# A change to a kernel

A Trainium2 kernel in Tile for eight cores. Each change is traced through the code before it is run; then its result is given, and at the end why.

## The inputs

From the reference program:

~~~python
D_MODEL = 1024
BATCH = 1
SEQ = 1024
DEPTH = 2
GRID_W = 64
CTX_LEN = 256
N_HEADS = 8
N_KV_HEADS = 2
HEAD_DIM = D_MODEL // N_HEADS
Q_PER_KV = N_HEADS // N_KV_HEADS
ROPE_THETA = 10000.0
Q_BLOCK = 128
CONV_WIDTH = D_MODEL // 2
CONV_TAPS = 3
SGU_WIDTH = D_MODEL // 2
SGU_GROUPS = 8
SGU_GROUP_DIM = SGU_WIDTH // SGU_GROUPS
CHUNK = 128
MIX_IN = 3 * CONV_WIDTH + 2 * SGU_WIDTH
MIX_OUT = CONV_WIDTH + SGU_WIDTH
FFN_HIDDEN = -(-8 * D_MODEL // (3 * 256)) * 256
ALPHA = (2.0 * DEPTH) ** 0.25
BETA = (8.0 * DEPTH) ** -0.25
N_EVEN = (DEPTH + 1) // 2
N_ODD = DEPTH // 2
LN_EPS = 1e-5
RMS_EPS = 1e-6
kernel_name = "hybrid_conv_sgu_gqa_prefix_deepnorm"
_drawn_inputs = setup_float32
def setup_float32(seed: int = 0) -> dict:
    key = jax.random.key(0)
    ks = jax.random.split(key, 21)
    f32 = jnp.float32
    nrm = lambda k, shape, s: jax.random.normal(k, shape, f32) * s
    D = D_MODEL
    return {
        "x": nrm(ks[0], (BATCH, SEQ, D), 1.0),
        "c": nrm(ks[1], (BATCH, D), 1.0),
        "ctx": nrm(ks[2], (BATCH, CTX_LEN, D), 1.0),
        "c_ctx": nrm(ks[3], (D,), 1.0),
        "ada_w": nrm(ks[4], (DEPTH, D, 6 * D), 0.5 * D ** -0.5),
        "ada_b": nrm(ks[5], (DEPTH, 6 * D), 0.01),
        "ln_g": 1.0 + nrm(ks[6], (DEPTH, 2, D), 0.05),
        "ln_b": nrm(ks[7], (DEPTH, 2, D), 0.01),
        "ffn_w_in": nrm(ks[8], (DEPTH, D, 2 * FFN_HIDDEN), D ** -0.5),
        "ffn_w_out": nrm(ks[9], (DEPTH, FFN_HIDDEN, D), BETA * FFN_HIDDEN ** -0.5),
        "mix_w_in": nrm(ks[10], (N_EVEN, D, MIX_IN), D ** -0.5),
        "conv_w": nrm(ks[11], (N_EVEN, CONV_TAPS, CONV_WIDTH), CONV_TAPS ** -0.5),
        "sgu_ln_g": 1.0 + nrm(ks[12], (N_EVEN, SGU_WIDTH), 0.05),
        "sgu_ln_b": nrm(ks[13], (N_EVEN, SGU_WIDTH), 0.01),
        "sgu_w": nrm(ks[14], (N_EVEN, SGU_GROUPS, CHUNK, CHUNK), CHUNK ** -0.5),
        "sgu_b": 1.0 + nrm(ks[15], (N_EVEN, SGU_GROUPS, CHUNK), 0.01),
        "mix_w_out": nrm(ks[16], (N_EVEN, MIX_OUT, D), BETA * MIX_OUT ** -0.5),
        "attn_w_qkv": nrm(ks[17], (N_ODD, D, (N_HEADS + 2 * N_KV_HEADS) * HEAD_DIM), D ** -0.5),
        "q_norm_g": 1.0 + nrm(ks[18], (N_ODD, HEAD_DIM), 0.05),
        "k_norm_g": 1.0 + nrm(ks[19], (N_ODD, HEAD_DIM), 0.05),
        "attn_w_out": nrm(ks[20], (N_ODD, N_HEADS * HEAD_DIM, D), BETA * (N_HEADS * HEAD_DIM) ** -0.5),
    }
def setup_float32(seed=0):
    import zlib
    import numpy as np
    out = dict(_drawn_inputs(seed))
    spreads = {}
    factors = {'ctx': 8.0,
     'c_ctx': 8.0,
     'ada_b': 8.0,
     'ln_b': 2.796,
     'sgu_ln_g': 8.0,
     'sgu_ln_b': 8.0,
     'sgu_b': 8.0,
     'q_norm_g': 8.0,
     'k_norm_g': 8.0}
    for name, (base, spread) in spreads.items():
        noise = np.random.default_rng([zlib.crc32(name.encode()), seed]).standard_normal(out[name].shape)
        drawn = base * np.exp(spread * noise) if base else spread * noise
        out[name] = __import__('jax').numpy.asarray(drawn.astype(out[name].dtype))
    for name, factor in factors.items():
        out[name] = (out[name] * factor).astype(out[name].dtype)
    return out
def setup_inputs():
    return {k: jnp.asarray(v).astype(jnp.bfloat16) for k, v in setup_float32(0).items()}
~~~

## The kernel

This version passes the check below. Parts that the changes do not touch are left out, as marked.

~~~python
import numpy as np
import ml_dtypes
from concourse import mybir, bass
from concourse.libnrt import PhysicalAddress, logical_to_physical_core_id
DBG = False
BF = mybir.dt.bfloat16
F32 = mybir.dt.float32
I32 = mybir.dt.int32
ALU = mybir.AluOpType
ACTF = mybir.ActivationFunctionType
AX = mybir.AxisListType
ALPHA = (2.0 * 2) ** 0.25
H2 = ALPHA / 2
EPS_LN = 1e-5
EPS_RMS = 1e-6
D = 1024
HID = 1408
NM = 11
SAME_DIE = [True] * 4 + [False] * 4
def input_shard_spec():
    return {
        "ffn_w_out": (None, "hbm", None),
        "attn_w_out": (None, "hbm", None),
        "sgu_w": (None, "hbm", None, None),
        "sgu_b": (None, "hbm", None),
        "conv_w": (None, None, "hbm"),
        "sgu_ln_g": (None, "hbm"),
        "sgu_ln_b": (None, "hbm"),
    }
# ... lines 30 to 43 left out
def kernel(tc, ins, outs):
    nc = tc.nc
    out = outs[0]
    V, A, G, T = nc.vector, nc.scalar, nc.gpsimd, nc.tensor
# ... lines 48 to 67 left out
    def dump(name, ap):
        if DBG:
            d = nc.dram_tensor("dbg_" + name, list(ap.shape), ap.dtype)
            nc.sync.dma_start(out=d[tuple(slice(None) for _ in ap.shape)], in_=ap)
    from contextlib import ExitStack
    with ExitStack() as es:
        cp = es.enter_context(tc.sbuf_pool(name="cp", bufs=1))
        wp = es.enter_context(tc.sbuf_pool(name="wp", bufs=1))
        ap_ = es.enter_context(tc.sbuf_pool(name="acts", bufs=1))
        tp = es.enter_context(tc.sbuf_pool(name="tmp", bufs=2))
        psa = es.enter_context(tc.psum_pool(name="psa", bufs=3))
        pb_stack = ExitStack()
        pstate = {"b": pb_stack.enter_context(tc.psum_pool(name="psb0", bufs=5)), "n": 0}
        def psum(shape, dt=F32, name="ps"):
            if pstate["b"] is None:
                return psa.tile(shape, dt, name=name, tag="ps")
            pstate["n"] += 1
            pool = psa if (pstate["n"] * 3) % 8 < 3 else pstate["b"]
            return pool.tile(shape, dt, name=name, tag="ps")
        SYNC = mybir.DependencyInfo(mybir.DependencyClass.Sync, mybir.DependencyReason.DATA)
        bulk = []
        def wload(dst, src, after=None, depth=3):
            d = nc.sync.dma_start(out=dst, in_=src)
            if len(bulk) >= depth:
                tc.add_manual_dep(d.ins, bulk[-depth].ins.name, SYNC, reason="pace bulk loads")
            if after is not None:
                tc.add_manual_dep(d.ins, after.ins.name, SYNC, reason="hold a load back")
            bulk.append(d)
        cvec = cp.tile([128, 2, 8], BF, name="cvec")
        nc.scalar.dma_start(out=cvec[:, 0, :], in_=ins["c"][0, :].rearrange("(p k) -> p k", k=8))
        nc.scalar.dma_start(out=cvec[:, 1, :], in_=ins["c_ctx"][:].rearrange("(p k) -> p k", k=8))
        idn = cp.tile([128, 128], BF, name="idn")
        nc.scalar.dma_start(out=idn[:], in_=idn_d[:, :])
        warm = cp.tile([128, 1], F32, name="warm")
        V.memset(warm[:], 0.0)
        A.activation(out=warm[:], in_=warm[:], func=ACTF.Silu)
        adaw = [wp.tile([128, 8, 256], BF, name="adaw0", tag="ada0"),
                wp.tile([128, 8, 512], BF, name="adaw1", tag="ada1"),
                None]
        atag = ["ada0", "ada1", "wB"]
        acols = [(0, 0, 256), (0, 2048, 512), (1, 0, 768)]
        adab = [cp.tile([1, 256], BF, name="adab0"), cp.tile([1, 512], BF, name="adab1"), cp.tile([1, 768], BF, name="adab2")]
        def load_ada(i, parts):
            l, c0, n = acols[i]
            if adaw[i] is None:
                adaw[i] = wp.tile([128, 8, n], BF, name=f"adaw{i}", tag=atag[i])
            src = ins["ada_w"][l, :, bass.ds(pid * n + c0, n)].rearrange("(p k) n -> p k n", k=8)
            for q in range(parts):
                k0, k1 = q * 8 // parts, (q + 1) * 8 // parts
                wload(adaw[i][:, k0:k1, :], src[:, k0:k1, :])
            nc.sync.dma_start(out=adab[i][:], in_=ins["ada_b"][l:l + 1, bass.ds(pid * n + c0, n)])
        load_ada(0, 2)
        big = ap_.tile([128, 4 * D], BF, name="big")
        xt = big[:].rearrange("p (a d) -> p a d", a=4)
        nc.sync.dma_start(out=xt[:, 0:2, :], in_=ins["x"][0, bass.ds(g * 256, 256), :].rearrange("(a p) d -> p a d", p=128))
        nc.sync.dma_start(out=xt[0:64, 2, :], in_=ins["ctx"][0, bass.ds(g * 64, 64), :])
        nc.sync.dma_start(out=xt[64:128, 2, :], in_=ins["ctx"][0, bass.ds(go * 64, 64), :])
        mw = ins["mix_w_in"]
        wv = wp.tile([128, 8, 512], BF, name="wv", tag="wA")
        wmix = wp.tile([128, 4, 8, 256], BF, name="wmix", tag="wB")
        wload(wv[:, :, 0:256], mw[0, :, bass.ds(j * 256 + 2048, 256)].rearrange("(k p) n -> p k n", p=128), depth=8)
        sT = cp.tile([128, 2, 8], BF, name="sT")
        A.activation(out=sT[:], in_=cvec[:], func=ACTF.Silu)
        nc.sync.dma_start(out=xt[0:1, 3, :], in_=ins["x"][0, bass.ds(((g * 256 + 1023) & 1023).with_bounds(min_val=0, max_val=1023), 1), :])
        nc.sync.dma_start(out=xt[1:2, 3, :], in_=ins["x"][0, bass.ds(((g * 256 + 256) & 1023).with_bounds(min_val=0, max_val=1023), 1), :])
        nc.sync.dma_start(out=xt[2:3, 3, :], in_=ins["ctx"][0, bass.ds(((g * 64 + 255) & 255).with_bounds(min_val=0, max_val=255), 1), :])
        nc.sync.dma_start(out=xt[3:4, 3, :], in_=ins["ctx"][0, bass.ds(((g * 64 + 64) & 255).with_bounds(min_val=0, max_val=255), 1), :])
        vecs = cp.tile([72, 128], BF, name="vecs")
        sw = cp.tile([128, 4, 128], BF, name="sw")
        swc = cp.tile([64, 4, 128], BF, name="swc")
        sb = cp.tile([1, 4, 128], BF, name="sb")
        sbc = cp.tile([1, 4, 64], BF, name="sbc")
        sgb = cp.tile([128, 2, 256], BF, name="sgb")
        mask = cp.tile([128, 4], F32, name="mask")
        perm = cp.tile([128, 128], BF, name="perm")
        rope = cp.tile([128, 2, 256], BF, name="rope")
        def small(dst, src):
            nc.sync.dma_start(out=dst, in_=src)
        def small_loads1():
            small(vecs[0:32, :], ins["ln_g"][:, :, :].rearrange("l i (k p) -> (l i k) p", p=128))
            small(vecs[32:64, :], ins["ln_b"][:, :, :].rearrange("l i (k p) -> (l i k) p", p=128))
            small(vecs[64:70, :], ins["conv_w"][0, :, :].rearrange("t (m p) -> (t m) p", p=128))
            small(vecs[70:71, :], ins["q_norm_g"][0:1, :])
            small(vecs[71:72, :], ins["k_norm_g"][0:1, :])
        def small_loads2():
            small(sgb[:, 0, :], ins["sgu_ln_g"][0, :].partition_broadcast(128))
            small(sgb[:, 1, :], ins["sgu_ln_b"][0, :].partition_broadcast(128))
            small(mask[:], mask_d[bass.ds(pid * 128, 128), :])
            small(sw[:], ins["sgu_w"][0].rearrange("g p q -> p g q"))
            small(sb[:], ins["sgu_b"][0:1, :, :])
            small(swc[:, :, 0:64], ins["sgu_w"][0, :, bass.ds(hf * 64, 64), bass.ds(hf * 64, 64)].rearrange("g p q -> p g q"))
            small(swc[:, :, 64:128], ins["sgu_w"][0, :, bass.ds(hf * 64, 64), bass.ds(hfo * 64, 64)].rearrange("g p q -> p g q"))
            small(sbc[:], ins["sgu_b"][0:1, :, bass.ds(hf * 64, 64)])
        wmo = wp.tile([128, 4, D], BF, name="wmo", tag="wC")
        CG = [(0, 4), (4, 4), (8, 3)]
        def load_ffn_in(l, ci, after=None):
            m0, n = CG[ci]
            w = wp.tile([128, 2, 8, n * 128], BF, name=f"fin{l}_{ci}", tag=f"fin{ci}")
            for gu in range(2):
                src = ins["ffn_w_in"][l, :, bass.ds(j * HID + gu * 2 * HID + m0 * 128, n * 128)].rearrange("(k p) n -> p k n", p=128)
                for k0 in (0, 4):
                    wload(w[:, gu, k0:k0 + 4, :], src[:, k0:k0 + 4, :], after=after)
            return w
        def load_ffn_out(l, after=None):
            wo = []
            for ci, (k0, n) in enumerate(((0, 6), (6, 5))):
                w = wp.tile([128, n, D], BF, name=f"fout{l}_{ci}", tag=f"fout{ci}")
                for q in range(0, n, 2):
                    q1 = min(q + 2, n)
                    wload(w[:, q:q1, :], ins["ffn_w_out"][l, (k0 + q) * 128:(k0 + q1) * 128, :].rearrange("(k p) n -> p k n", p=128), after=after)
                wo.append(w)
            return wo
        ones = cp.tile([128, 128], BF, name="ones")
        G.memset(ones[:], 1.0)
        onef = cp.tile([128, 128], BF, name="onef")
        G.memset(onef[:], 1.0)
        epsr = cp.tile([128, 1], F32, name="epsr")
        G.memset(epsr[:], EPS_RMS)
        lsc = cp.tile([128, 1], F32, name="lsc")
        G.memset(lsc[:], float(-0.5 * np.log(128.0)))
        TS = [128, 192]
        rcv = [[ap_.tile([128, 8, TS[s]], BF, name=f"rcv{b}_{s}") for s in range(2)] for b in range(2)] * 2
        mrow = [cp.tile([16, 2 * n], BF, name=f"mrow{i}") for i, (_, _, n) in enumerate(acols)]
        kl = ap_.tile([128, 4, 256], BF, name="kl")
        kc = ap_.tile([128, 4, 64], BF, name="kc")
        vl = ap_.tile([128, 4, 2, 128], BF, name="vl")
        vc = ap_.tile([128, 2, 128], BF, name="vc")
        fin = ap_.tile([128, 8, D], BF, name="fin", tag="fin")
# ... lines 196 to 198 left out
        with tc.collective(replica_groups=[list(range(8))], shared_outs=shared, sems=22) as cc:
            S = list(cc.sems)
            gath_sem, kv_sem, fin_sem = S[0:3], S[3], S[4:6]
            ex_sem = S[6:22]
            mods = [cp.tile([128, 48, 2], F32, name=f"mods{l}") for l in range(2)]
            def ada_send(i):
                l, c0, n = acols[i]
                mine = cp.tile([2, 2, n], BF, name=f"mine{i}", tag="mine")
                for h0 in range(0, n, 512):
                    w = min(512, n - h0)
                    p = psum([2, w], name="adaps")
                    for k in range(8):
                        T.matmul(out=p[:], lhsT=sT[:, :, k], rhs=adaw[i][:, k, h0:h0 + w], start=(k == 0), stop=False)
                    T.matmul(out=p[:], lhsT=ones[0:1, 0:2], rhs=adab[i][:, h0:h0 + w], start=False, stop=True)
                    last = V.tensor_copy(out=mine[:, 0, h0:h0 + w], in_=p[:])
                    V.tensor_tensor(out=mine[:, 1, h0:h0 + w], in0=p[:], in1=mine[:, 0, h0:h0 + w], op=ALU.subtract)
                cc.remote_dma_broadcast_einops(mrow[i][:], mine[:].rearrange("p a n -> p (a n)"), remote_sem=gath_sem[i], repeat="R p f -> S (R p) f")
                cc.wait_inc(gath_sem[i], 16, acquire=[mrow[i][:]])
                return last
            def ada_recv(i):
                l, c0, n = acols[i]
                nt = n // 128
                t0 = c0 // 128
                p = psum([128, nt, 8, 2], name="modps")
                for t in range(nt):
                    pt = p[:, t].rearrange("p r k -> p (r k)")
                    T.matmul(out=pt, lhsT=mrow[i][:, t * 128:(t + 1) * 128], rhs=idn[0:16, 0:16], start=True, stop=False)
                    T.matmul(out=pt, lhsT=mrow[i][:, n + t * 128:n + (t + 1) * 128], rhs=idn[0:16, 0:16], start=False, stop=True)
                V.tensor_copy(out=mods[l][:, t0:t0 + 8 * nt, :].rearrange("p (r t) k -> p t r k", t=nt), in_=p[:])
# ... lines 228 to 241 left out
            XW = 388
            xT = finf[:, 0:8 * XW].rearrange("p (k t) -> p k t", k=8)
            hT = finf[:, 8 * XW:16 * XW].rearrange("p (k t) -> p k t", k=8)
            for a in range(4):
                p = psum([128, 8, 128], BF, name="xps")
                w = 4 if a == 3 else 128
                for k in range(8):
                    T.transpose(out=p[:, k, 0:w], in_=xt[0:w, a, k * 128:(k + 1) * 128], identity=idn[0:w, 0:w])
                if a < 2:
                    (A.copy if a else V.tensor_copy)(out=xT[:, :, 1 + a * 128:129 + a * 128], in_=p[:])
                elif a == 2:
                    V.tensor_copy(out=xT[:, :, 259:323], in_=p[:, :, 0:64])
                    A.copy(out=xT[:, :, 324:388], in_=p[:, :, 64:128])
                else:
                    V.tensor_copy(out=xT[:, :, 0:1], in_=p[:, :, 0:1])
                    V.tensor_copy(out=xT[:, :, 257:259], in_=p[:, :, 1:3])
                    V.tensor_copy(out=xT[:, :, 323:324], in_=p[:, :, 3:4])
            ada_recv(0)
            sc1 = cp.tile([128, 8, 2], F32, name="sc1")
            V.tensor_scalar(out=sc1[:], in0=mods[0][:, 8:16, :], scalar1=1.0, scalar2=None, op0=ALU.add)
            for k in range(8):
                V.tensor_scalar(out=hT[:, k, 0:258], in0=xT[:, k, 0:258], scalar1=sc1[:, k, 0:1], scalar2=mods[0][:, k, 0:1], op0=ALU.mult, op1=ALU.add)
            for k in range(8):
                if k < 4:
                    V.tensor_scalar(out=hT[:, k, 258:388], in0=xT[:, k, 258:388], scalar1=sc1[:, k, 1:2], scalar2=mods[0][:, k, 1:2], op0=ALU.mult, op1=ALU.add)
                else:
                    A.activation(out=hT[:, k, 258:388], in_=xT[:, k, 258:388], func=ACTF.Identity, scale=sc1[:, k, 1:2], bias=mods[0][:, k, 1:2])
            ax = [ap_.tile([128, 8, TS[s]], BF, name=f"ax{s}", tag=f"axn{s}") for s in range(2)]
            G.tensor_scalar(out=ax[0][:], in0=xT[:, :, 1:129], scalar1=H2, scalar2=None, op0=ALU.mult)
            G.tensor_scalar(out=ax[1][:, :, 0:128], in0=xT[:, :, 129:257], scalar1=H2, scalar2=None, op0=ALU.mult)
            G.tensor_scalar(out=ax[1][:, :, 128:192], in0=xT[:, :, 259:323], scalar1=H2, scalar2=None, op0=ALU.mult)
            dump("hT", hT)
            pv = psum([128, 72], BF, name="vecps")
            T.transpose(out=pv[:], in_=vecs[:], identity=idn[0:72, 0:72])
            vecT = cp.tile([128, 72], F32, name="vecT")
            V.tensor_copy(out=vecT[:], in_=pv[:])
            lng = lambda l, i: vecT[:, (l * 2 + i) * 8:(l * 2 + i) * 8 + 8]
            lnb = lambda l, i: vecT[:, 32 + (l * 2 + i) * 8:32 + (l * 2 + i) * 8 + 8]
            cw = lambda t, m: vecT[:, 64 + 2 * t + m:65 + 2 * t + m]
            qg, kg = vecT[:, 70:71], vecT[:, 71:72]
            ga = cp.tile([128, 32], F32, name="ga")
            ba = cp.tile([128, 32], F32, name="ba")
            G.tensor_scalar(out=ga[:], in0=vecT[:, 0:32], scalar1=H2, scalar2=None, op0=ALU.mult)
            G.tensor_scalar(out=ba[:], in0=vecT[:, 32:64], scalar1=H2, scalar2=None, op0=ALU.mult)
            swT = cp.tile([128, 4, 128], BF, name="swT")
            p = psum([128, 4, 128], BF, name="swps")
            for i in range(4):
                T.transpose(out=p[:, i, :], in_=sw[:, i, :], identity=idn[:])
            V.tensor_copy(out=swT[:], in_=p[:])
            swcT = cp.tile([128, 4, 64], BF, name="swcT")
            p = psum([128, 4, 64], BF, name="swps2")
            for i in range(4):
                T.transpose(out=p[:, i, :], in_=swc[:, i, :], identity=idn[0:64, 0:64])
            V.tensor_copy(out=swcT[:], in_=p[:])
            def vtile(k, a):
                if a < 2:
                    return hT[:, k, 1 + a * 128:129 + a * 128]
                return vcx[:, k, :]
            vcx = finf[:, 16 * XW:16 * XW + 1024].rearrange("p (k t) -> p k t", k=8)
            G.tensor_copy(out=vcx[:, :, 0:64], in_=hT[:, :, 259:323])
            G.tensor_copy(out=vcx[:, :, 64:128], in_=hT[:, :, 324:388])
            vst = cp.tile([128, 3, 6], F32, name="vst")
            vmv = cp.tile([128, 3, 2], F32, name="vmv")
            vg = [ap_.tile([128, 512], F32, name=f"vg{a}", tag=t) for a, t in enumerate(("h0", "h1", "snd0"))]
            for a in range(3):
                p = psum([128, 512], name="vps")
                for k in range(8):
                    T.matmul(out=p[:], lhsT=vtile(k, a), rhs=wv[:, k, :], start=(k == 0), stop=(k == 7))
                A.activation(out=vg[a][:], in_=p[:], func=ACTF.Gelu)
                V.bn_stats(out=vst[:, a, :], in_=vg[a][:])
                V.bn_aggr(out=vmv[:, a, :], in_=vst[:, a, :])
            def rsqrt_small(y, v, n, nm):
                hv_ = tp.tile([128, n], F32, name=nm + "h", tag="rs_h")
                t_ = tp.tile([128, n], F32, name=nm + "t", tag="rs_t")
                V.tensor_scalar(out=y.bitcast(I32), in0=v.bitcast(I32), scalar1=-0.5, scalar2=1597463007.0, op0=ALU.mult, op1=ALU.add)
                V.tensor_scalar(out=hv_[:], in0=v, scalar1=-0.5, scalar2=None, op0=ALU.mult)
                for _ in range(2):
                    for i in range(n):
                        V.scalar_tensor_tensor(out=t_[:, i:i + 1], in0=y[:, i:i + 1], scalar=hv_[:, i:i + 1], in1=y[:, i:i + 1], op0=ALU.mult, op1=ALU.mult)
                    V.scalar_tensor_tensor(out=y, in0=t_[:], scalar=1.5, in1=y, op0=ALU.add, op1=ALU.mult)
            vve = cp.tile([128, 3], F32, name="vve")
            vrs = cp.tile([128, 3], F32, name="vrs")
            V.tensor_scalar(out=vve[:], in0=vmv[:, :, 1], scalar1=EPS_LN, scalar2=None, op0=ALU.add)
            rsqrt_small(vrs[:], vve[:], 3, "vr")
            vn = finf[:, 16 * XW + 1024:16 * XW + 1792].rearrange("p (k t) -> p k t", k=3)
            for a in range(3):
                V.tensor_scalar(out=vg[a][:, 0:256], in0=vg[a][:, 0:256], scalar1=vmv[:, a, 0:1], scalar2=vrs[:, a:a + 1], op0=ALU.subtract, op1=ALU.mult)
                V.tensor_tensor(out=vg[a][:, 0:256], in0=vg[a][:, 0:256], in1=sgb[:, 0, :], op=ALU.mult)
                V.tensor_tensor(out=vn[:, a, :], in0=vg[a][:, 0:256], in1=sgb[:, 1, :], op=ALU.add)
            dump("vn", vn)
            NW = 324
            zc = finf[:, 0:648].rearrange("p (k t) -> p k t", k=2)
            ym = [finf[:, 1296:1808].rearrange("p (k t) -> p k t", k=4), finf[:, 1808:2576].rearrange("p (k t) -> p k t", k=4)]
            def proj(w, m, n0, n1):
                p = psum([128, n1 - n0], name="mxps")
                for k in range(8):
                    T.matmul(out=p[:], lhsT=wmix[:, w, k, m * 128:(m + 1) * 128], rhs=hT[:, k, n0:n1], start=(k == 0), stop=(k == 7))
                return p
            halo = [[(0, 0)], [(1, 257), (2, 258), (3, 323)]]
            crange = [(0, 130), (128, 324)]
            segs = [[(1, 0, 128)], [(129, 0, 128), (259, 128, 64)]]
            ug = [finf[:, 648:1292].rearrange("p (k t) -> p k t", k=2), None]
            def gate_conv(s):
                n0, n1 = crange[s]
                w = n1 - n0
                for m in range(2):
                    pc = proj(0, m, n0, n1)
                    gcs = tp.tile([128, w], BF, name="gcs", tag="w1k", bufs=5)
                    A.copy(out=gcs[:], in_=pc[:])
                    ph = proj(1, m, n0, n1)
                    z = tp.tile([128, w], BF, name="zc", tag="w1k", bufs=5)
                    V.tensor_tensor(out=z[:], in0=gcs[:], in1=ph[:], op=ALU.mult)
                    for i, c in halo[s]:
                        V.tensor_scalar(out=z[:, c - n0:c - n0 + 1], in0=z[:, c - n0:c - n0 + 1], scalar1=mask[:, i:i + 1], scalar2=None, op0=ALU.mult)
                    c1 = tp.tile([128, w - 2], BF, name="c1", tag="w1k", bufs=5)
                    cv = zc[:, m, n0:n0 + w - 2]
                    V.tensor_scalar(out=c1[:], in0=z[:, 0:w - 2], scalar1=cw(0, m), scalar2=None, op0=ALU.mult)
                    V.scalar_tensor_tensor(out=cv, in0=z[:, 1:w - 1], scalar=cw(1, m), in1=c1[:], op0=ALU.mult, op1=ALU.add)
                    V.scalar_tensor_tensor(out=cv, in0=z[:, 2:w], scalar=cw(2, m), in1=cv, op0=ALU.mult, op1=ALU.add)
            def gate_out(s):
                n0, n1 = crange[s]
                for m in range(2):
                    pb = proj(2, m, n0 + 1, n1 - 1)
                    for c, d, w in segs[s]:
                        V.tensor_tensor(out=ym[s][:, m, d:d + w], in0=zc[:, m, c - 1:c - 1 + w], in1=pb[:, c - n0 - 1:c - n0 - 1 + w], op=ALU.mult)
                for m in range(2):
                    pu = proj(3, m, n0 + 1, n1 - 1)
                    A.activation(out=ug[0][:, m, n0:n1 - 2], in_=pu[:], func=ACTF.Gelu)
            def spatial(s):
                for m in range(2):
                    p = psum([128, 256], name="sps")
                    T.matmul(out=p[:], lhsT=vn[:, s, m * 128:(m + 1) * 128], rhs=swT[:, 2 * m:2 * m + 2, :].rearrange("p a q -> p (a q)"), start=True, stop=False)
                    T.matmul(out=p[:], lhsT=ones[0:1, :], rhs=sb[:, 2 * m:2 * m + 2, :].rearrange("p a q -> p (a q)"), start=False, stop=True)
                    c = 129 * s if s else 1
# ... lines 376 to 378 left out
                    if s == 0:
                        continue
                    p = psum([128, 128], name="spc")
                    T.matmul(out=p[:], lhsT=vn[:, 2, m * 128:(m + 1) * 128], rhs=swcT[:, 2 * m:2 * m + 2, :].rearrange("p a q -> p (a q)"), start=True, stop=False)
                    T.matmul(out=p[:], lhsT=ones[0:1, :], rhs=sbc[:, 2 * m:2 * m + 2, :].rearrange("p a q -> p (a q)"), start=False, stop=True)
                    for hh in range(2):
                        q0, q1 = hh * 64, hh * 64 + 64
                        V.tensor_tensor(out=ym[1][q0:q1, 2 + m, 128:192], in0=ug[0][q0:q1, m, 258:322], in1=p[q0:q1, hh * 64:hh * 64 + 64], op=ALU.mult)
            def parts_of(l, s):
                if s == 0 or l == 1:
                    return [(0, 0, 128)]
                return [(0, 0, 128), (1, 128, 192)]
            nex = [0]
            PIECES = ((0, 6), (6, 8))
            def rview(b, s, tw):
                flat = rcv[b][s][:].rearrange("p k t -> p (k t)")
                return flat[:, 0:8 * tw].rearrange("p (k t) -> p k t", k=8)
            def out_proj(b, s, l, lhs, nk, rhs, axs, gate):
                parts = parts_of(l, s)
                tw = parts[-1][2]
                snd = ap_.tile([128, 8, tw], BF, name=f"snd{b}_{s}", tag=f"snd{s}")
                for m0, m1 in PIECES:
                    for m2 in range(m0, m1, 2):
                        p = psum([128, 2, tw], name="ops")
                        for dm in range(2):
                            m = m2 + dm
                            for k in range(nk):
                                T.matmul(out=p[:, dm, :], lhsT=lhs(k, m), rhs=rhs(k), start=(k == 0), stop=(k == nk - 1))
                            for kind, a0, a1 in parts:
                                V.scalar_tensor_tensor(out=snd[:, m, a0:a1], in0=p[:, dm, a0:a1], scalar=mods[l][:, gate * 8 + m, kind:kind + 1], in1=axs[:, m, a0:a1], op0=ALU.mult, op1=ALU.add)
                    sem = ex_sem[nex[0]]
                    nex[0] += 1
                    src, dst = snd[:, m0:m1, :], rview(b, s, tw)[:, m0:m1, :]
                    for arm in tc.SwitchCoreId([mybir.EngineType.Pool], n=128):
                        pa = PhysicalAddress.from_phys(arm.pa.phys ^ 1)
                        cc.remote_dma(dst, src, remote_sem=sem, pid=pa.pnc, routing_id=pa.rid, dma_engine_mask=0xffff)
                    cc.wait_inc(sem, 16, acquire=[dst], expected_ns=1200)
                return snd
            def ln_stats(b, s, l, snd):
                parts = parts_of(l, s)
                np_, tw = len(parts), parts[-1][2]
                z = rview(b, s, tw)
                for m0, m1 in PIECES:
                    zadd = V.tensor_tensor(out=z[:, m0:m1, 0:tw], in0=snd[:, m0:m1, 0:tw], in1=z[:, m0:m1, 0:tw], op=ALU.add)
                gp = psum([128, np_, 129], name="gram")
                for i, (kind, a0, a1) in enumerate(parts):
                    c0 = a1 - 128
                    for k in range(8):
                        T.matmul(out=gp[:, i, 0:128], lhsT=z[:, k, c0:c0 + 128], rhs=z[:, k, c0:c0 + 128], start=(k == 0), stop=(k == 7))
                    for k in range(8):
                        T.matmul(out=gp[:, i, 128:129], lhsT=z[:, k, c0:c0 + 128], rhs=ones[:, 0:1], start=(k == 0), stop=(k == 7))
                st = tp.tile([128, 4, 2], F32, name="st", tag="st")
                junk = tp.tile([128, 128], BF, name="junk", tag="junk", bufs=1)
                for i in range(np_):
                    V.scalar_tensor_tensor(out=junk[:], in0=gp[:, i, 0:128], scalar=1.0 / D, in1=idn[:], op0=ALU.mult, op1=ALU.mult, accum_out=st[:, 0, i:i + 1])
                nmu, va, rs = (tp.tile([128, np_], F32, name=nm, tag=nm) for nm in ("nmu", "va", "rs"))
                V.tensor_scalar(out=nmu[:], in0=gp[:, :, 128], scalar1=-1.0 / D, scalar2=None, op0=ALU.mult)
                for i in range(np_):
                    V.scalar_tensor_tensor(out=va[:, i:i + 1], in0=nmu[:, i:i + 1], scalar=nmu[:, i:i + 1], in1=st[:, 0, i:i + 1], op0=ALU.mult, op1=ALU.subtract, reverse1=True)
                V.tensor_scalar(out=va[:], in0=va[:], scalar1=0.0, scalar2=EPS_LN, op0=ALU.max, op1=ALU.add)
                rsqrt_small(rs[:], va[:], np_, "rn")
                dg = tp.tile([128, 2, tw], BF, name="dg", tag="dg")
                for i, (kind, a0, a1) in enumerate(parts):
                    eye = idn[:, 128 - (a1 - a0):128]
                    V.tensor_scalar(out=dg[:, 0, a0:a1], in0=eye, scalar1=rs[:, i:i + 1], scalar2=None, op0=ALU.mult)
                    V.tensor_scalar(out=dg[:, 1, a0:a1], in0=eye, scalar1=rs[:, i:i + 1], scalar2=nmu[:, i:i + 1], op0=ALU.mult, op1=ALU.mult)
                rp = psum([128, 2, tw], name="rmps")
                T.matmul(out=rp[:].rearrange("p a q -> p (a q)"), lhsT=ones[:], rhs=dg[:].rearrange("p a q -> p (a q)"), start=True, stop=True)
                rm = tp.tile([128, 2, tw], BF, name="rm", tag="rm")
                A.copy(out=rm[:], in_=rp[:])
                t = z
                V.tensor_tensor(out=t[:, :, 0:tw], in0=z[:, :, 0:tw], in1=rm[:, 0:1, :].broadcast_to([128, 8, tw]), op=ALU.mult)
                V.tensor_tensor(out=t[:, :, 0:tw], in0=t[:, :, 0:tw], in1=rm[:, 1:2, :].broadcast_to([128, 8, tw]), op=ALU.add)
                return t, zadd
            def derive(lo, i, ln_, sh, sc, nm):
                Gt = cp.tile([128, 8, 2], F32, name="G" + nm)
                Bt = cp.tile([128, 8, 2], F32, name="B" + nm)
                s1 = tp.tile([128, 8, 2], F32, name="s1", tag="s1")
                G.tensor_scalar(out=s1[:], in0=mods[ln_][:, sc * 8:sc * 8 + 8, :], scalar1=1.0, scalar2=None, op0=ALU.add)
                for kind in range(2):
                    G.tensor_tensor(out=Gt[:, :, kind], in0=s1[:, :, kind], in1=lng(lo, i), op=ALU.mult)
                    G.tensor_tensor(out=Bt[:, :, kind], in0=s1[:, :, kind], in1=lnb(lo, i), op=ALU.mult)
                G.tensor_tensor(out=Bt[:], in0=Bt[:], in1=mods[ln_][:, sh * 8:sh * 8 + 8, :], op=ALU.add)
                return Gt, Bt
            def affine(b, s, l, t, GB, li, want_ax, ax_ctx):
                parts = parts_of(l, s)
                h = ap_.tile([128, 8, TS[s]], BF, name=f"h{b}_{s}", tag=f"h{s}")
                axn = ap_.tile([128, 8, TS[s]], BF, name=f"axn{b}_{s}", tag=f"axn{s}")
                Gt, Bt = GB
                for k in range(8):
                    for kind, a0, a1 in parts:
                        if kind == 1 or (s == 0 and k in (3, 5, 7)):
                            A.activation(out=h[:, k, a0:a1], in_=t[:, k, a0:a1], func=ACTF.Identity, scale=Gt[:, k, kind:kind + 1], bias=Bt[:, k, kind:kind + 1])
                        else:
                            V.tensor_scalar(out=h[:, k, a0:a1], in0=t[:, k, a0:a1], scalar1=Gt[:, k, kind:kind + 1], scalar2=Bt[:, k, kind:kind + 1], op0=ALU.mult, op1=ALU.add)
                a1 = parts[-1][2] if ax_ctx else 128
                for k in range(8):
                    G.tensor_scalar(out=axn[:, k, 0:a1], in0=t[:, k, 0:a1], scalar1=ga[:, li * 8 + k:li * 8 + k + 1], scalar2=ba[:, li * 8 + k:li * 8 + k + 1], op0=ALU.mult, op1=ALU.add)
                return h, axn
            hidv = [big[:, 0:NM * 128].rearrange("p (m t) -> p m t", m=NM), big[:, NM * 128:NM * 320].rearrange("p (m t) -> p m t", m=NM)]
            def ffn_in(b, s, l, h, wi):
                tw = parts_of(l, s)[-1][2]
                hid = hidv[s]
                for ms in ([[0, 1]] if s == 0 else [[0], [1]]) + [[m] for m in range(2, NM)]:
                    if len(ms) > 1:
                        pg = [[psum([128, tw], name="fpg")[:] for _ in range(2)] for _ in ms]
                    else:
                        one = psum([128, 2, tw], name="fps")
                        pg = [[one[:, 0, :], one[:, 1, :]]]
                    order = [(k, i, gu) for k in range(8) for i in range(len(ms)) for gu in range(2)]
                    if len(ms) == 1:
                        order.sort(key=lambda o: (o[2], o[0]))
                    for k, i, gu in order:
                        ci = 0 if ms[i] < 4 else (1 if ms[i] < 8 else 2)
                        mm = ms[i] - CG[ci][0]
                        T.matmul(out=pg[i][gu], lhsT=wi[ci][:, gu, k, mm * 128:(mm + 1) * 128], rhs=h[:, k, 0:tw], start=(k == 0), stop=(k == 7))
                    for m, p in zip(ms, pg):
                        sg = tp.tile([128, tw], BF, name="sg", tag="sg", bufs=3)
                        A.activation(out=sg[:], in_=p[0], func=ACTF.Silu)
                        V.tensor_tensor(out=hid[:, m, 0:tw], in0=sg[:], in1=p[1], op=ALU.mult)
                return hid
            def fo(wo):
                return lambda k, m: (wo[0][:, k, m * 128:(m + 1) * 128] if k < 6 else wo[1][:, k - 6, m * 128:(m + 1) * 128])
            gate_conv(0)
            gate_out(0)
            ada_send(1)
            ada_recv(1)
            GB00 = derive(0, 0, 0, 3, 4, "00")
            gate_conv(1)
            spatial(0)
            lhs_m = lambda k, m: wmo[:, k, m * 128:(m + 1) * 128]
            hs, axs, snds = [None] * 2, [None] * 2, [None] * 2
            snds[0] = out_proj(0, 0, 0, lhs_m, 4, lambda k: ym[0][:, k, :], ax[0], 2)
            gate_out(1)
            spatial(1)
            snds[1] = out_proj(0, 1, 0, lhs_m, 4, lambda k: ym[1][:, k, :], ax[1], 2)
            for s in range(2):
                t, held = ln_stats(0, s, 0, snds[s])
                hs[s], axs[s] = affine(0, s, 0, t, GB00, 0, True, True)
            dump("h1_0", hs[0][:])
            dump("h1_1", hs[1][:])
# ... lines 520 to 527 left out
            wqkv = wp.tile([128, 8, 768], BF, name="wqkv", tag="wB")
            aw = ins["attn_w_qkv"]
            for c0, c1, src in ((0, 128, j * 128 + 1024), (128, 256, j * 128 + 1280), (256, 512, j * 512), (512, 768, j * 512 + 256)):
                wload(wqkv[:, :, c0:c1], aw[0, :, bass.ds(src, c1 - c0)].rearrange("(k p) n -> p k n", p=128))
            wao = wp.tile([128, 4, D], BF, name="wao", tag="wA")
            for q in range(2):
                wload(wao[:, 2 * q:2 * q + 2, :], ins["attn_w_out"][0, 256 * q:256 * q + 256, :].rearrange("(k p) n -> p k n", p=128))
            snds = [out_proj(1, s, 0, fo(fout0), NM, lambda k, s=s: hids[s][:, k, :], axs[s], 5) for s in range(2)]
            for s in range(2):
                t, _ = ln_stats(1, s, 0, snds[s])
                hs[s], axs[s] = affine(1, s, 0, t, GB01, 1, True, False)
            dump("h2_0", hs[0][:])
            dump("h2_1", hs[1][:])
            qT = [ap_.tile([128, 4, 128], BF, name=f"qT{s}") for s in range(2)]
            rq = [cp.tile([128, 4], F32, name=f"rq{s}") for s in range(2)]
            nrq = [cp.tile([128, 4], F32, name=f"nrq{s}") for s in range(2)]
            def rope_apply(dst, src, nh, s, nm):
                pp = psum([128, nh, 128], name="rpps")
                T.matmul(out=pp[:].rearrange("p a q -> p (a q)"), lhsT=perm[:], rhs=src.rearrange("p a q -> p (a q)"), start=True, stop=True)
                a = tp.tile([128, nh, 128], BF, name=nm + "a", tag="w1k", bufs=5)
                bq = tp.tile([128, nh, 128], BF, name=nm + "b", tag="w1k", bufs=5)
                C = rope[:, 0:1, s * 128:(s + 1) * 128].broadcast_to([128, nh, 128])
                Sn = rope[:, 1:2, s * 128:(s + 1) * 128].broadcast_to([128, nh, 128])
                V.tensor_tensor(out=bq[:], in0=pp[:], in1=Sn, op=ALU.mult)
                V.tensor_tensor(out=a[:], in0=src, in1=C, op=ALU.mult)
                V.tensor_tensor(out=dst, in0=a[:], in1=bq[:], op=ALU.add)
            pin = nc.scalar.preload_act_table_set("natural_log_exp_and_others")
            tc.keep_in_program_order(pin)
            NOSYNC = mybir.DependencyInfo(mybir.DependencyClass.NoSync, mybir.DependencyReason.DATA)
            def ln_act(**kw):
                i = A.activation(func=ACTF.Ln, **kw)
                tc.add_manual_dep(i.ins, pin.ins.name, NOSYNC, reason="table set")
            for s in range(2):
# ... lines 561 to 565 left out
                k2 = tp.tile([128, tw], BF, name="k2", tag="k2", bufs=1)
# ... lines 567 to 569 left out
                lk = tp.tile([128, tw], F32, name="lk", tag="lk", bufs=1)
                ln_act(out=lk[:], in_=pss[:], scale=1.0 / 128, bias=epsr[:])
                A.activation(out=lk[:], in_=lk[:], func=ACTF.Exp, scale=-0.5)
                kn = tp.tile([128, 1, 128], BF, name="kn", tag="kn", bufs=1)
# ... lines 574 to 596 left out
            for s in range(2):
# ... lines 598 to 602 left out
                qn = tp.tile([128, 4, 128], BF, name="qn", tag="w1k", bufs=5)
                qop = V.tensor_scalar(out=qn[:], in0=pq[:], scalar1=qg, scalar2=None, op0=ALU.mult)
                q2 = tp.tile([128, 4, 128], BF, name="q2", tag="w1k", bufs=5)
# ... lines 606 to 609 left out
                lq = tp.tile([128, 4], F32, name="lq", tag="lq")
# ... lines 611 to 619 left out
            att = wp.tile([128, 4 * 1280], BF, name="att", tag="wC")
            atv = att[:].rearrange("p (b a q) -> p b a q", b=4, a=10)
            oT = [ap_.tile([128, 4, 128], BF, name=f"oT{s}") for s in range(2)]
# ... lines 623 to 629 left out
            Sb = sp_pool.tile([128, 2, 1280], F32, name="scores")
# ... lines 631 to 633 left out
            def scores(u):
# ... lines 635 to 640 left out
                mx = tp.tile([128, 1], F32, name="mx", tag="mx")
                V.reduce_max(out=mx[:], in_=sp, axis=AX.X)
                nb = tp.tile([128, 1], F32, name="nb", tag="nb")
                V.tensor_tensor(out=nb[:], in0=mx[:], in1=nrq[s][:, hd:hd + 1], op=ALU.mult)
                P = atv[:, u % 2]
                sm = tp.tile([128, 1], F32, name="sm", tag="sm")
# ... lines 647 to 650 left out
            def values(u):
                s, hd = divmod(u, 4)
                P, sm = state.pop(u)
                if hd == 0:
                    otoks[s] = tp.tile([128, 4, 128], BF, name="otok", tag="w1k", bufs=5)
                rs_ = tp.tile([128, 1], F32, name="rs_", tag="rs_")
                V.reciprocal(out=rs_[:], in_=sm[:])
                PT = atv[:, 2 + u % 2]
# ... lines 659 to 690 left out
            for s in range(2):
                t, _ = ln_stats(3, s, 1, snds[s])
                xo = ap_.tile([128, 8, TS[s]], BF, name=f"xo{s}", tag=f"h{s}")
# ... lines 694 to 718 left out
~~~

## The check

Each version is built for the chip and then run in the instruction-level simulator with its race detector on. The run must end, and the outputs must be finite and agree with the reference within bounds. A version can fail by a data race, a semaphore race, a deadlock, NaN or inf, wrong values, a read of memory that it has not written, or a refusal by the build. The simulator fills memory that was never written with NaN and refuses most reads of bytes that still belong to an earlier tile. Tile gives a tile its slot at its first write; tiles of one tag take their slots in the order in which the code first writes them, while other ready work may be reordered; a deadlock over slots is found when the kernel is built.

## Change 1, to the kernel above

~~~diff
--- before.py
+++ after.py
@@ -267,32 +267,10 @@
                 else:
                     A.activation(out=hT[:, k, 258:388], in_=xT[:, k, 258:388], func=ACTF.Identity, scale=sc1[:, k, 1:2], bias=mods[0][:, k, 1:2])
             ax = [ap_.tile([128, 8, TS[s]], BF, name=f"ax{s}", tag=f"axn{s}") for s in range(2)]
-            G.tensor_scalar(out=ax[0][:], in0=xT[:, :, 1:129], scalar1=H2, scalar2=None, op0=ALU.mult)
-            G.tensor_scalar(out=ax[1][:, :, 0:128], in0=xT[:, :, 129:257], scalar1=H2, scalar2=None, op0=ALU.mult)
-            G.tensor_scalar(out=ax[1][:, :, 128:192], in0=xT[:, :, 259:323], scalar1=H2, scalar2=None, op0=ALU.mult)
+            G.tensor_scalar(out=ax[0][:], in0=xT[:, :, 1:129], scalar1=ALPHA, scalar2=None, op0=ALU.mult)
+            G.tensor_scalar(out=ax[1][:, :, 0:128], in0=xT[:, :, 129:257], scalar1=ALPHA, scalar2=None, op0=ALU.mult)
+            G.tensor_scalar(out=ax[1][:, :, 128:192], in0=xT[:, :, 259:323], scalar1=ALPHA, scalar2=None, op0=ALU.mult)
             dump("hT", hT)
-            pv = psum([128, 72], BF, name="vecps")
-            T.transpose(out=pv[:], in_=vecs[:], identity=idn[0:72, 0:72])
-            vecT = cp.tile([128, 72], F32, name="vecT")
-            V.tensor_copy(out=vecT[:], in_=pv[:])
-            lng = lambda l, i: vecT[:, (l * 2 + i) * 8:(l * 2 + i) * 8 + 8]
-            lnb = lambda l, i: vecT[:, 32 + (l * 2 + i) * 8:32 + (l * 2 + i) * 8 + 8]
-            cw = lambda t, m: vecT[:, 64 + 2 * t + m:65 + 2 * t + m]
-            qg, kg = vecT[:, 70:71], vecT[:, 71:72]
-            ga = cp.tile([128, 32], F32, name="ga")
-            ba = cp.tile([128, 32], F32, name="ba")
-            G.tensor_scalar(out=ga[:], in0=vecT[:, 0:32], scalar1=H2, scalar2=None, op0=ALU.mult)
-            G.tensor_scalar(out=ba[:], in0=vecT[:, 32:64], scalar1=H2, scalar2=None, op0=ALU.mult)
-            swT = cp.tile([128, 4, 128], BF, name="swT")
-            p = psum([128, 4, 128], BF, name="swps")
-            for i in range(4):
-                T.transpose(out=p[:, i, :], in_=sw[:, i, :], identity=idn[:])
-            V.tensor_copy(out=swT[:], in_=p[:])
-            swcT = cp.tile([128, 4, 64], BF, name="swcT")
-            p = psum([128, 4, 64], BF, name="swps2")
-            for i in range(4):
-                T.transpose(out=p[:, i, :], in_=swc[:, i, :], identity=idn[0:64, 0:64])
-            V.tensor_copy(out=swcT[:], in_=p[:])
             def vtile(k, a):
                 if a < 2:
                     return hT[:, k, 1 + a * 128:129 + a * 128]
@@ -319,6 +297,18 @@
                     for i in range(n):
                         V.scalar_tensor_tensor(out=t_[:, i:i + 1], in0=y[:, i:i + 1], scalar=hv_[:, i:i + 1], in1=y[:, i:i + 1], op0=ALU.mult, op1=ALU.mult)
                     V.scalar_tensor_tensor(out=y, in0=t_[:], scalar=1.5, in1=y, op0=ALU.add, op1=ALU.mult)
+            pv = psum([128, 72], BF, name="vecps")
+            T.transpose(out=pv[:], in_=vecs[:], identity=idn[0:72, 0:72])
+            vecT = cp.tile([128, 72], F32, name="vecT")
+            V.tensor_copy(out=vecT[:], in_=pv[:])
+            lng = lambda l, i: vecT[:, (l * 2 + i) * 8:(l * 2 + i) * 8 + 8]
+            lnb = lambda l, i: vecT[:, 32 + (l * 2 + i) * 8:32 + (l * 2 + i) * 8 + 8]
+            cw = lambda t, m: vecT[:, 64 + 2 * t + m:65 + 2 * t + m]
+            qg, kg = vecT[:, 70:71], vecT[:, 71:72]
+            ga = cp.tile([128, 32], F32, name="ga")
+            ba = cp.tile([128, 32], F32, name="ba")
+            G.tensor_scalar(out=ga[:], in0=vecT[:, 0:32], scalar1=ALPHA, scalar2=None, op0=ALU.mult)
+            G.tensor_scalar(out=ba[:], in0=vecT[:, 32:64], scalar1=ALPHA, scalar2=None, op0=ALU.mult)
             vve = cp.tile([128, 3], F32, name="vve")
             vrs = cp.tile([128, 3], F32, name="vrs")
             V.tensor_scalar(out=vve[:], in0=vmv[:, :, 1], scalar1=EPS_LN, scalar2=None, op0=ALU.add)
@@ -351,13 +341,14 @@
                     ph = proj(1, m, n0, n1)
                     z = tp.tile([128, w], BF, name="zc", tag="w1k", bufs=5)
                     V.tensor_tensor(out=z[:], in0=gcs[:], in1=ph[:], op=ALU.mult)
+                    E = V
                     for i, c in halo[s]:
-                        V.tensor_scalar(out=z[:, c - n0:c - n0 + 1], in0=z[:, c - n0:c - n0 + 1], scalar1=mask[:, i:i + 1], scalar2=None, op0=ALU.mult)
+                        E.tensor_scalar(out=z[:, c - n0:c - n0 + 1], in0=z[:, c - n0:c - n0 + 1], scalar1=mask[:, i:i + 1], scalar2=None, op0=ALU.mult)
                     c1 = tp.tile([128, w - 2], BF, name="c1", tag="w1k", bufs=5)
                     cv = zc[:, m, n0:n0 + w - 2]
-                    V.tensor_scalar(out=c1[:], in0=z[:, 0:w - 2], scalar1=cw(0, m), scalar2=None, op0=ALU.mult)
-                    V.scalar_tensor_tensor(out=cv, in0=z[:, 1:w - 1], scalar=cw(1, m), in1=c1[:], op0=ALU.mult, op1=ALU.add)
-                    V.scalar_tensor_tensor(out=cv, in0=z[:, 2:w], scalar=cw(2, m), in1=cv, op0=ALU.mult, op1=ALU.add)
+                    E.tensor_scalar(out=c1[:], in0=z[:, 0:w - 2], scalar1=cw(0, m), scalar2=None, op0=ALU.mult)
+                    E.scalar_tensor_tensor(out=cv, in0=z[:, 1:w - 1], scalar=cw(1, m), in1=c1[:], op0=ALU.mult, op1=ALU.add)
+                    E.scalar_tensor_tensor(out=cv, in0=z[:, 2:w], scalar=cw(2, m), in1=cv, op0=ALU.mult, op1=ALU.add)
             def gate_out(s):
                 n0, n1 = crange[s]
                 for m in range(2):
@@ -405,7 +396,7 @@
                             for k in range(nk):
                                 T.matmul(out=p[:, dm, :], lhsT=lhs(k, m), rhs=rhs(k), start=(k == 0), stop=(k == nk - 1))
                             for kind, a0, a1 in parts:
-                                V.scalar_tensor_tensor(out=snd[:, m, a0:a1], in0=p[:, dm, a0:a1], scalar=mods[l][:, gate * 8 + m, kind:kind + 1], in1=axs[:, m, a0:a1], op0=ALU.mult, op1=ALU.add)
+                                A.activation(out=snd[:, m, a0:a1], in_=p[:, dm, a0:a1], func=ACTF.Copy, scale=mods[l][:, gate * 8 + m, kind:kind + 1])
                     sem = ex_sem[nex[0]]
                     nex[0] += 1
                     src, dst = snd[:, m0:m1, :], rview(b, s, tw)[:, m0:m1, :]
@@ -413,13 +404,15 @@
                         pa = PhysicalAddress.from_phys(arm.pa.phys ^ 1)
                         cc.remote_dma(dst, src, remote_sem=sem, pid=pa.pnc, routing_id=pa.rid, dma_engine_mask=0xffff)
                     cc.wait_inc(sem, 16, acquire=[dst], expected_ns=1200)
-                return snd
-            def ln_stats(b, s, l, snd):
+                for m0, m1 in PIECES:
+                    V.tensor_tensor(out=axs[:, m0:m1, 0:tw], in0=snd[:, m0:m1, :], in1=axs[:, m0:m1, 0:tw], op=ALU.add)
+                return axs
+            def ln_stats(b, s, l, own):
                 parts = parts_of(l, s)
                 np_, tw = len(parts), parts[-1][2]
                 z = rview(b, s, tw)
                 for m0, m1 in PIECES:
-                    zadd = V.tensor_tensor(out=z[:, m0:m1, 0:tw], in0=snd[:, m0:m1, 0:tw], in1=z[:, m0:m1, 0:tw], op=ALU.add)
+                    zadd = V.tensor_tensor(out=z[:, m0:m1, 0:tw], in0=own[:, m0:m1, 0:tw], in1=z[:, m0:m1, 0:tw], op=ALU.add)
                 gp = psum([128, np_, 129], name="gram")
                 for i, (kind, a0, a1) in enumerate(parts):
                     c0 = a1 - 128
@@ -501,6 +494,16 @@
                 return lambda k, m: (wo[0][:, k, m * 128:(m + 1) * 128] if k < 6 else wo[1][:, k - 6, m * 128:(m + 1) * 128])
             gate_conv(0)
             gate_out(0)
+            swT = cp.tile([128, 4, 128], BF, name="swT")
+            p = psum([128, 4, 128], BF, name="swps")
+            for i in range(4):
+                T.transpose(out=p[:, i, :], in_=sw[:, i, :], identity=idn[:])
+            V.tensor_copy(out=swT[:], in_=p[:])
+            swcT = cp.tile([128, 4, 64], BF, name="swcT")
+            p = psum([128, 4, 64], BF, name="swps2")
+            for i in range(4):
+                T.transpose(out=p[:, i, :], in_=swc[:, i, :], identity=idn[0:64, 0:64])
+            V.tensor_copy(out=swcT[:], in_=p[:])
             ada_send(1)
             ada_recv(1)
             GB00 = derive(0, 0, 0, 3, 4, "00")
~~~

### Trace

1. The hunks in order.
 - `ax[0]`, `ax[1]`: scale goes from `H2` to `ALPHA` (tags `axn0`, `axn1`); the `vecT` and `swT`/`swcT` blocks leave this place.
 - The `pv`/`vecT`/`ga`/`ba` block reappears after the body of `rsqrt_small`, with `ga` and `ba` scaled by `ALPHA`.
 - `gate_conv`: `E = V`, the same four instructions through `E`.
 - `out_proj`: the V op that fused `axs` becomes `A.activation(func=ACTF.Copy, scale=mods...)` into `snd`. After the sends, V adds `snd` into `axs`, which is returned.
 - `ln_stats`: the argument is `own`, shape `[128, 8, TS[s]]`.
 - The `swT`/`swcT` block reappears after `gate_out(0)`.

2. Arithmetic of the residual. Before, each core of a pair sent `gate*p + H2*x`; the sum over two cores is `gate*(p0+p1) + ALPHA*x`. Now the sent piece is `gate*p`, own is `gate*p0 + ALPHA*x`, and `z = own + received` gives `gate*(p0+p1) + ALPHA*x`. Could one site keep `H2`? The `ax` lines, `ga` and `ba` are its three uses, and all are changed. `axn = t*ga + ba` is therefore ALPHA times the normalised, affine stream. The values agree.

3. Ranges of the new add. `axs[:, m0:m1, 0:tw] += snd[:, m0:m1, :]`, pieces (0,6) and (6,8).
 - b=0, s=0: tw=128, `ax[0]` fully written. b=0, s=1: tw=192; `ax[1]` is written on 0:128 and 128:192.
 - b=1, s=1, l=0: tw=192; the first `affine` has `ax_ctx=True`, so `a1=192`.
 - After `affine(1, ..., True, False)`, only 0:128 is written; layer 1 has tw=128 in `parts_of`. No unwritten column is read.
 - `snd` is `[128, 8, tw]`, so the shapes match; all eight m are written by the loops m2 = 0, 2, 4 and 6.
 The ranges close.

4. Is `axs` used afterwards by someone who wants the unmodified value? The printed calls use `axs[s]` only as the argument of `out_proj`, then `affine` replaces it. The b=2 and b=3 calls lie in lines left out. `snds[s]` now holds an `axn` tile, and the printed b=3 call `ln_stats(3, s, 1, snds[s])` needs columns 0:128, which it has.

5. Legality of the ACT instruction. Input `p[:, dm, a0:a1]` is F32 in PSUM, output bf16 in SBUF, scale a `[128,1]` F32 operand from `mods`. The Trainium skill (ScalarE page) gives scale as an immediate or a per-partition pointer, and ScalarE may read PSUM. Copy is in every table set as filler, so it forces no new set. `gate*8+m` is 16..23 and 40..47, within 48. No bias is given, so no extra operand. The skill notes special operand handling for Copy's id without details; no printed line conflicts with a scale operand.

6. PSUM sharing. ACT now evacuates half `dm=0` of tile `p` while PE writes half `dm=1` of the same bank (tw=192: 2*192*4 = 1536 bytes). Is a bank collision possible? The accesses are in one tile, and Tile serialises same-bank pairs of two engines in a tensor, as it did for V. The `dm=1` start clears bits only, and the `dm=0` group is already complete. Closed.

7. Slots. `snd{s}` has one buffer: the next `snd` waits for the remote DMA's read and V's add, both issued before it in code. `axn{s}` has one buffer: the old tile is last read by `ln_stats`' add. For b=0: snd(0) -> axs add -> z add -> t -> new `axn` written by G. The add does not wait on the new tile, so no cycle arises. `vg[2]` uses tag `snd0` (2048 bytes) and is last read before `vn`, earlier than snd(0); unchanged.

8. `vecT` at its new place. Its first readers outside the block are `cw` in `gate_conv(0)` and `lng`/`lnb` in `derive`; both are called later. `vecs` is filled by `small_loads1`, whose call is left out but untouched. The names `lng`, `cw`, `qg` and `ga` are used at run time only after the block. `pv` is 128x72 in PSUM bf16, all written by the transpose and released by the copy.

9. `swT`, `swcT`: first read in `spatial(0)` and `spatial(1)`, after `gate_conv(1)`; the block stands before that. Rebinding `p` affects no closure, as the functions bind their own `p`. The psum counter shifts which pool serves which tile, but every tile is drained by V or A soon after, before many later tiles are asked for. No tile is held across the eight slots. In `gate_conv`, `E` is `V`, so nothing differs.

10. Semaphores. Each `out_proj` still uses two of `ex_sem`; 8 calls use 16, and `S[6:22]` has 16. Each wait is for 16 on its own semaphore. Nothing there changes.

11. Reuse of receive buffers. `rcv = [...] * 2`, so b=2 lands in the buffer of b=0, and b=3 in that of b=1. A partner may write b+2 after it has our b+1 piece. Which local reads of rcv(b) precede our b+1 send? V and A read `t` to form `h`, and `snd(b+1)` depends on `h` through the matmuls. G also reads `t` for `axn`. Formerly `snd(b+1)` contained `axs`, so the send depended on G's reads. Now `snd(b+1)` does not contain it: a data edge is gone.

12. What still orders G's reads? The send is issued on Pool: `tc.SwitchCoreId([mybir.EngineType.Pool], n=128)`. G's axn instructions of stage b precede it in the code on the same Pool queue, and become ready with `t`, long before the FFN or attention yields `snd(b+1)`. Issue order is not completion order across the Q7 cores by the GPSIMD page, which warns that consecutive Pool instructions are no barrier between cores, so queue order alone is weaker than the lost data edge.
 Between them lie the matmul chain, A's evacuations and a semaphore wait on Pool for `snd`. The partner must also take its own `wait_inc`, run `ln_stats`, and go through attention (b=0) or the later attention output and FFN (b=1) before writing again. A real overlap is far off; a race report depends on whether the detector counts Pool's order as sufficient.

13. Is there a second edge? For b=0, V's own add at b=1 waits for G's axn(0), but it stands after the send. The kv exchange might add an edge to the partner; its lines are left out. So Pool order is the printed support.

14. Numerics: `snd`, `own` and `z` each round once to bf16, one rounding more than before, and the two cores of a pair may differ in the last bit. That is small against a bf16 reference, and LayerNorm follows.

15. Weighing. Algebra, ranges, slots, legality and moved producers close. The riskiest access is G's read of `t` in `affine` against the partner's b+2 write, held by the Pool-issued send behind those G instructions in `out_proj`. A race there is possible but not certain on any schedule; the forecast is a pass.

Verdict before the run: it passes the check (chance of passing: 73 in 100).

### Result

The version failed with a data race.

~~~text
concourse.bass_interp.WorkerRaceCondition: Worker process crashed during simulation: 1 (exit code 1), 2 (exit code 1), 3 (exit code 1), 4 (exit code 1), 6 (exit code 1)
Worker 1 raised bass_rust.RaceCondition: Multi-core race on rcv1_1_164: prior op issued by core 0, current op issued by core 1 (detected on core 0)
WRITE(rcv1_1_164) without proper synchronization with prior op READ(rcv1_1_164) which is core 0 Pool instruction #60, but this WRITE is only synchronized with core 0 Pool instructions through #59.
Prior Instruction I-2837 :  PL TensorScalarPtr wait:S[DVE_88]>=225 out=[dt.bfloat16@axn1_1_2820_set:[[1536, 128], [1, 128]]] in=[dt.bfloat16@rcv1_1_164_set:[[1536, 128], [1, 128]], dt.float32@ga_349_set+8:[[32, 128], [1, 1]], dt.float32@ba_350_set+8:[[32, 128], [1, 1]]] op0=AluOpType.mult reverse0=False op1=AluOpType.add reverse1=False apply_transpose=False is_tensor_scalar_addr=False is_scalar_tensor_tensor=False is_tensor_tensor_scan=False negate_second_output=False  layer=timed_kernel
Current Instruction I-6553 :  PL RemoteDMAHostgenTriggerAnt wait:S[monotonic_255]>=R[Pool_monotonic_255_cnt] out=[dt.bfloat16@rcv1_1_164_set:[[1536, 128], [1, 768]]] in=[dt.bfloat16@snd3_1_6471_set:[[1024, 128], [1, 768]]] local_sem_update=SyncUpdate(sync_type='semaphore', id=137, ant_name='DMAHOSTGEN2_88', update_mode='sem-add-imm', update_value=16, update_reg=None) dma_engine_masks=[65535] alu_ops=[0] n_srcs=[1] n_dsts=[1] dst_core_ids=[4] dst_routing_ids=[0] dst_write_sems=[121] dst_write_sem_names=['collective_20_88'] src_core_ids=[256] src_read_sems=[256] src_read_sem_names=['']  layer=ti [cut]
Prior Instruction Traceback:
File "kernel.py", line 541, in kernel
hs[s], axs[s] = affine(1, s, 0, t, GB01, 1, True, False)
File "kernel.py", line 469, in affine
G.tensor_scalar(out=axn[:, k, 0:a1], in0=t[:, k, 0:a1], scalar1=ga[:, li * 8 + k:li * 8 + k + 1], scalar2=ba[:, li * 8 + k:li * 8 + k + 1], op0=ALU.mult, op1=ALU.add)
~~~

## Trying a fix

Steps 11 and 12 found it: core 0's Pool #60 reads `rcv1_1` for `axn1_1`, while core 1's `snd3_1` send is ordered only through #59. A repair must complete those reads before `snd` of the next exchange is written, so every send inherits the edge.

~~~diff
--- before.py
+++ after.py
@@ -381,4 +381,5 @@
                 return [(0, 0, 128), (1, 128, 192)]
             nex = [0]
+            axrd = {0: [], 1: []}
             PIECES = ((0, 6), (6, 8))
             def rview(b, s, tw):
@@ -397,5 +398,7 @@
                                 T.matmul(out=p[:, dm, :], lhsT=lhs(k, m), rhs=rhs(k), start=(k == 0), stop=(k == nk - 1))
                             for kind, a0, a1 in parts:
-                                A.activation(out=snd[:, m, a0:a1], in_=p[:, dm, a0:a1], func=ACTF.Copy, scale=mods[l][:, gate * 8 + m, kind:kind + 1])
+                                ev = A.activation(out=snd[:, m, a0:a1], in_=p[:, dm, a0:a1], func=ACTF.Copy, scale=mods[l][:, gate * 8 + m, kind:kind + 1])
+                                for r in axrd[s]:
+                                    tc.add_manual_dep(ev.ins, r.ins.name, SYNC, reason="receive buffer read before send")
                     sem = ex_sem[nex[0]]
                     nex[0] += 1
@@ -466,6 +469,7 @@
                             V.tensor_scalar(out=h[:, k, a0:a1], in0=t[:, k, a0:a1], scalar1=Gt[:, k, kind:kind + 1], scalar2=Bt[:, k, kind:kind + 1], op0=ALU.mult, op1=ALU.add)
                 a1 = parts[-1][2] if ax_ctx else 128
+                axrd[s] = []
                 for k in range(8):
-                    G.tensor_scalar(out=axn[:, k, 0:a1], in0=t[:, k, 0:a1], scalar1=ga[:, li * 8 + k:li * 8 + k + 1], scalar2=ba[:, li * 8 + k:li * 8 + k + 1], op0=ALU.mult, op1=ALU.add)
+                    axrd[s].append(G.tensor_scalar(out=axn[:, k, 0:a1], in0=t[:, k, 0:a1], scalar1=ga[:, li * 8 + k:li * 8 + k + 1], scalar2=ba[:, li * 8 + k:li * 8 + k + 1], op0=ALU.mult, op1=ALU.add))
                 return h, axn
             hidv = [big[:, 0:NM * 128].rearrange("p (m t) -> p m t", m=NM), big[:, NM * 128:NM * 320].rearrange("p (m t) -> p m t", m=NM)]
~~~

Each ACT evacuation now waits for the eight Pool reads of the previous stage's `t`. The send waits for the evacuations, and the partner's write two stages later follows its receipt of that send. Both buffers and both `s` are covered. The Pool reads need nothing from the later `snd`, so no cycle arises. The risks are how manual edges behave across the switch arms, and a second fault hidden by this one; both look smaller than the support for a pass. Chance of passing: 82 in 100.

The patched version passed the check.

The pass bears out the missing edge; nothing was run on a chip. The patch cures the fault: the sends wait for the Pool reads through the evacuations. "every send inherits the edge" is false: `axrd` is empty in exchange 0, where no earlier read needs it. "A repair must complete those reads before `snd` of the next exchange is written" is stricter than needed: it is enough that they are complete before the send. It gives up overlap of evacuations with those reads. Probably the edge on the piece with m 6 and 7 suffices, as the partner's Gram matmuls take all eight k.

## Why change 1 failed

A remote write into a reused receive buffer needs a completion edge from each earlier local read of it. Since `rcv` ends in `* 2`, the owner's intervening exchange can carry that edge here, and before the change it did. Before the change, `in1=axs[:, m, a0:a1]` carried that edge into `snd`. Afterwards the V add that waits for Pool stands behind the sends and feeds none of them.

On a chip only the checker objects, likely: the send is queued on Pool behind these reads, and the partner's write comes an exchange and further compute later (not run).

The trace in hindsight. Step 11 reached the cause: "a data edge is gone". Step 12 then set it aside with "A real overlap is far off" and left open whether the detector counts Pool's order; step 15 called the send "behind those G instructions" a hold. The same step 12 had quoted the GPSIMD warning that consecutive Pool instructions are no barrier, so the order was already known not to be completion.

Step 13 tried only b=0. Asking the same for b=1 into b=3 leads to core 0's exchange-2 pieces, and nothing printed that feeds them waits for the Pool reads of `affine(1, ...)`. The patched version supplies that wait at the evacuations.

Step 6 is loose too: a start matmul clears bits over the bank and also overwrites its own output columns. That does not affect its conclusion.

To carry over. When a term is taken out of data sent to a partner, check which reads of a reused receive buffer were ordered only through that term. Require a completion edge from each such read to a send or signal that the partner's next write into the buffer waits for, and do not accept distance in time or a place on the Pool queue instead.
